# Rescheduled state chain with named slots, split log banks at the start, a three-stage output pipeline, 128-row stores and matrix building moved to GpSimd

A Trainium2 kernel in Tile, reviewed for correctness before it was run.

## The reference

~~~python
import numpy as np
def setup_inputs():
    batch, seq_len, d_model = (16, 2048, 256)
    return {'w': np.random.randn(d_model).astype(np.float32) * 0.1, 'u': np.random.randn(d_model).astype(np.float32), 'k': np.random.randn(batch, seq_len, d_model).astype(np.float32), 'v': np.random.randn(batch, seq_len, d_model).astype(np.float32)}
def reference(w: np.ndarray, u: np.ndarray, k: np.ndarray, v: np.ndarray) -> np.ndarray:
    batch, seq_len, d_model = k.shape
    output = np.zeros_like(v)
    for b in range(batch):
        aa = np.zeros(d_model, dtype=np.float32)
        bb = np.zeros(d_model, dtype=np.float32)
        pp = np.full(d_model, -1e+38, dtype=np.float32)
        for t in range(seq_len):
            kk = k[b, t, :].copy()
            vv = v[b, t, :].copy()
            ww = u + kk
            qq = np.maximum(pp, ww)
            e1 = np.exp(pp - qq)
            e2 = np.exp(ww - qq)
            output[b, t, :] = (e1 * aa + e2 * vv) / (e1 * bb + e2 + 1e-08)
            ww = pp - w + kk
            qq = np.maximum(ww, kk)
            e1 = np.exp(ww - qq)
            e2 = np.exp(kk - qq)
            aa = e1 * aa + e2 * vv
            bb = e1 * bb + e2
            pp = qq
    return output.astype(np.float32)
import numpy as _np_drawn
_drawn = setup_inputs
def setup_inputs():
    _np_drawn.random.seed(64133007)
    return _drawn()
~~~

## The kernel before

This version passed the check below.

~~~python
from contextlib import ExitStack
import concourse.bass as bass
import concourse.tile as tile
from concourse import bass_utils, mybir
from concourse._compat import with_exitstack
F32 = mybir.dt.float32
F32R = mybir.dt.float32r
BF16 = mybir.dt.bfloat16
ALU = mybir.AluOpType
ACT = mybir.ActivationFunctionType
@with_exitstack
def kernel_body(
    ctx: ExitStack,
    tc: tile.TileContext,
    w: bass.AP,
    u: bass.AP,
    k: bass.AP,
    v: bass.AP,
    out: bass.AP,
):
    nc = tc.nc
    pinned = {}
    def K(ins):
        block, e, new = nc.cur_bb.bb, ins.ins.engine, []
        for i in reversed(block.instructions):
            if i.engine == e:
                new.append(i)
                if i.name == pinned.get(e):
                    break
        for a, b in zip(new[1:], new):
            tc.add_manual_dep(b, a.name, mybir.DependencyInfo(
                mybir.DependencyClass.NoSync, mybir.DependencyReason.DATA), reason="order")
        pinned[e] = new[0].name
        return ins
    PE, DVE, SC, POOL, SP = nc.tensor, nc.vector, nc.scalar, nc.gpsimd, nc.sync
    B, T, Dm = k.shape
    HS = 63
    TC = 2 * HS
    T0 = T % TC
    NST = T // TC
    D = 2 * Dm
    GB = T0
    NG = 3
    NH = NG * GB
    AHEAD = 4
    LAG = 10
    RS = 2.0 ** -43
    LNRS = 43 * 0.6931471805599453
    CAP = 68.0
    NEAR = 44.0
    consts = ctx.enter_context(tc.tile_pool(name="consts", bufs=1))
    kpool = ctx.enter_context(tc.tile_pool(name="kpool", bufs=AHEAD))
    vpool = ctx.enter_context(tc.tile_pool(name="vpool", bufs=AHEAD))
    vbpool = ctx.enter_context(tc.tile_pool(name="vbpool", bufs=2))
    ezpool = ctx.enter_context(tc.tile_pool(name="ezpool", bufs=7))
    rpool = ctx.enter_context(tc.tile_pool(name="rpool", bufs=5))
    small = ctx.enter_context(tc.tile_pool(name="small", bufs=2))
    tiny = ctx.enter_context(tc.tile_pool(name="tiny", bufs=1))
    psd = ctx.enter_context(tc.tile_pool(name="psd", bufs=1, space=bass.MemoryType.PSUM))
    psn = ctx.enter_context(tc.tile_pool(name="psn", bufs=1, space=bass.MemoryType.PSUM))
    pst = ctx.enter_context(tc.tile_pool(name="pst", bufs=1, space=bass.MemoryType.PSUM))
    first_phase = ctx.enter_context(ExitStack())
    psx = first_phase.enter_context(tc.tile_pool(name="psx", bufs=1, space=bass.MemoryType.PSUM))
    pairs = []
    for c in range(NST):
        for p in range(4):
            if (c, p) == (0, 2):
                pairs += [(-1, 0), (-1, 1)]
            pairs.append((c, p))
    NP = len(pairs)
    kr_of, vr_of = {}, {}
    def is_head(n):
        return pairs[n][0] < 0
    def tiles_of(n):
        return 1 if pairs[n] == (-1, 1) else 2
    def head_view(x, g):
        b = 6 * g
        e = min(b + 6, B)
        return e - b, x[b:e, 0:T0, :].rearrange("n t d -> t n d")
    def load(n):
        kr = kpool.tile([128, 4, Dm], F32, tag="kr", name="kr")
        vr = vpool.tile([128, 4, Dm], F32, tag="vr", name="vr")
        kr_of[n], vr_of[n] = kr, vr
        c, p = pairs[n]
        if is_head(n):
            if p == 1:
                K(POOL.memset(kr[64:96, 0:2, :], 0.0))
                K(POOL.memset(vr[64:96, 0:2, :], 0.0))
            for t, x in ((kr, k), (vr, v)):
                for g in range(NG):
                    b = 6 * g + 4 * p
                    e = min(b + 2 * tiles_of(n), B)
                    if b < e:
                        K(SP.dma_start(out=t[g * GB:(g + 1) * GB, 0:e - b, :],
                                        in_=x[b:e, 0:T0, :].rearrange("n t d -> t n d")))
        else:
            t0 = T0 + c * TC
            r = min(128, T - t0)
            for t, x, eng in ((kr, k, SP if n <= AHEAD else POOL), (vr, v, SP if n else SC)):
                K(eng.dma_start(
                    out=t[0:r, :, :], in_=x[4 * p:4 * p + 4, t0:t0 + r, :].rearrange("n t d -> t n d")))
    crow = rpool.tile([128, 2, D], F32, tag="rd", name="crow").rearrange("p i (n d) -> p (i n) d", n=2)
    for r, x in ((96, w), (97, u)):
        K(SC.dma_start(out=crow[r:128:2, :, :], in_=bass.AP(
            tensor=x.tensor, offset=x.offset, ap=[[0, 16], [0, 4], list(x.ap[0])])))
    for n in range(2):
        load(n)
    K(SC.preload_act_table_set("natural_log_exp_and_others"))
    def matrix(name, dt, width=128):
        return consts.tile([128, width], dt, tag=name, name=name)
    GE, NE = ALU.is_ge, ALU.not_equal
    def select(ap, cmp, fill, base, cm, n, step):
        K(POOL.affine_select(out=ap, in_=ap, pattern=[[step, n]], compare_op=cmp,
                             fill=fill, base=base, channel_multiplier=cm))
    def fill(ap, value):
        K(DVE.memset(ap.bitcast(F32) if ap.dtype == F32R else ap, value))
    M1, I1, IO, IOh = [matrix(x, F32) for x in ("M1", "I1", "IO", "IOh")]
    cc = matrix("cc", F32, 8)
    K(POOL.memset(cc, 0.0))
    def unit(j, r):
        select(cc[:, j:j + 1], NE, 1.0, r, -1, 1, 0)
    unit(2, TC)
    unit(3, TC + 1)
    K(POOL.memset(M1, -1.0))
    select(M1, GE, 0.0, -1, -1, 128, 1)
    K(POOL.iota(IO[:, 0:TC], pattern=[[0, 2], [1, HS]], base=0, channel_multiplier=0,
                allow_small_or_imprecise_dtypes=True))
    K(POOL.memset(I1, 0.0))
    select(I1, NE, 1.0, 0, -1, 128, 1)
    K(POOL.memset(cc[:, 4:5], 0.5))
    K(POOL.memset(cc[:, 5:6], CAP - LNRS))
    select(cc[:, 4:5], GE, 0.0, -HS, 1, 1, 0)
    select(cc[:, 4:5], GE, 0.0, TC - 1, -1, 1, 0)
    def head_blocks(f):
        fill(f[0:GB, GB:NH], 0.0)
        fill(f[GB:2 * GB, 2 * GB:NH], 0.0)
    NLE, NLZ, NLEh, NLZh = [matrix(x, F32R) for x in ("NLE", "NLZ", "NLEh", "NLZh")]
    def step_matrices(E, Z, rows, N, io):
        cw, cu = cc[:, rows:rows + 1], cc[:, rows + 1:rows + 2]
        K(DVE.scalar_tensor_tensor(E[:, 0:N], io[:, 0:N], cw, M1[:, 0:N], ALU.mult, ALU.add))
        K(DVE.scalar_tensor_tensor(Z[:, 0:N], I1[:, 0:N], cu, E[:, 0:N], ALU.add, ALU.add))
        K(DVE.tensor_scalar(E[:, 0:N], E[:, 0:N], cw, None, ALU.add))
    for f in (NLE, NLZ):
        fill(f[:, TC:128], 0.0)
    step_matrices(NLE, NLZ, 2, TC, IO)
    for f in (NLE, NLZ):
        fill(f[0:HS, HS:TC], 0.0)
    K(DVE.tensor_single_scalar(NLE[96:128, TC:128], cc[96:128, 2:3].broadcast_to([32, 2]),
                               -0.5 * HS, op=ALU.mult))
    fill(NLE[0:HS, TC:TC + 1], 0.5)
    K(DVE.scalar_tensor_tensor(NLE[:, TC + 1:128], cc[:, 2:3], -0.5 * HS, cc[:, 4:5], ALU.mult, ALU.add))
    for n in range(2, AHEAD):
        load(n)
    kms = [consts.tile([128, 4, Dm], F32R, tag=f"km{j}", name=f"km{j}") for j in range(2)]
    for t in kms:
        K(SC.activation(t[96:128, :, :], crow[96:128, :, :], ACT.Copy))
    OHE, OHV, OHhE, OHhV = [matrix(x, BF16, 56) for x in ("OHE", "OHV", "OHhE", "OHhV")]
    def matrices_for_sums():
        for t, x in ((OHE, 8), (OHV, 24)):
            fill(t, 0.0)
            fill(t[0:HS, x:x + 1], 1.0)
            K(DVE.tensor_single_scalar(t[:, x + 8:x + 9], cc[:, 4:5], 2.0, op=ALU.mult))
        K(DVE.tensor_copy(OHE[:, 40:49:8], cc[:, 2:4]))
    def patterns_for_head():
        unit(0, NH)
        unit(1, NH + 1)
        K(POOL.iota(IOh[:, 0:NH], pattern=[[0, NG], [1, GB]], base=0, channel_multiplier=0,
                    allow_small_or_imprecise_dtypes=True))
        K(POOL.memset(OHhE, 0.0))
        K(POOL.memset(OHhV, 0.0))
        for g in range(NG):
            K(POOL.memset(OHhE[g * GB:(g + 1) * GB, 8 + 3 * g:9 + 3 * g], 1.0))
            K(POOL.memset(OHhV[g * GB:(g + 1) * GB, 24 + 3 * g:25 + 3 * g], 1.0))
            select(OHhE[:, 40 + 3 * g:41 + 3 * g], NE, 1.0, NH + g, -1, 1, 0)
    def matrices_for_head():
        step_matrices(NLEh, NLZh, 0, NH, IOh)
        for f in (NLEh, NLZh):
            head_blocks(f)
            fill(f[:, NH:128], 0.0)
        for g in range(NG):
            fill(NLEh[g * GB:(g + 1) * GB, NH + g:NH + g + 1], 0.5)
        K(DVE.tensor_single_scalar(NLEh[96:98, NH:NH + NG], cc[96:98, 0:1].broadcast_to([2, NG]),
                                   -0.5 * GB, op=ALU.mult))
    Id, IdN, Lh, LhN, Lf, LfN = [matrix(x, BF16) for x in ("Id", "IdN", "Lh", "LhN", "Lf", "LfN")]
    def matrices_for_outputs():
        K(DVE.tensor_copy(Id, I1))
        K(DVE.tensor_single_scalar(IdN, I1, RS, op=ALU.mult))
        for t, s in ((Lh, 1.0), (LhN, RS)):
            K(DVE.tensor_single_scalar(t, M1, -s, op=ALU.mult))
            head_blocks(t)
            fill(t[:, NH:128], 0.0)
    def more_matrices_for_outputs():
        Lx = matrix("Lx", F32)
        K(DVE.tensor_scalar(Lx, M1, -1.0, None, ALU.mult))
        fill(Lx[0:HS, HS:TC], 0.0)
        K(DVE.tensor_scalar(Lx[:, 0:HS], Lx[:, 0:HS], cc[:, 2:3], None, ALU.add))
        K(DVE.tensor_scalar(Lx[:, HS:TC], Lx[:, HS:TC], cc[:, 3:4], None, ALU.add))
        fill(Lx[:, TC:128], 0.0)
        K(DVE.tensor_copy(Lf, Lx))
        K(DVE.tensor_single_scalar(LfN, Lx, RS, op=ALU.mult))
    EZ, X_of, KM = {}, {}, {}
    def round_k(n):
        r = NH if is_head(n) else TC
        i = 2 * tiles_of(n)
        if is_head(n):
            KM[n] = rpool.tile([128, 2, D], F32, tag="rd", name="kmh").rearrange(
                "p i (n d) -> p (i n) d", n=2).bitcast(F32R)
            K(SC.activation(KM[n][96:98], crow[96:98], ACT.Copy))
        else:
            KM[n] = kms[n % 2]
        K(DVE.tensor_copy(KM[n][0:r, 0:i, :], kr_of.pop(n)[0:r, 0:i, :]))
    def logs(n):
        kr = NH + 2 if is_head(n) else 128
        X = psx.tile([128, 2, 2, D], F32, tag="X", name="X")
        km = KM.pop(n).rearrange("p (i n) d -> p i (n d)", i=2)
        for q, m in enumerate((NLEh, NLZh) if is_head(n) else (NLE, NLZ)):
            for i in range(tiles_of(n)):
                K(PE.matmul(X[:, q, i, :], m[0:kr, :], km[0:kr, i, :], start=True, stop=True))
        X_of[n] = X
    def ez_of(n):
        j = 2 * (n % 2)
        return EZ[n // 2][:, :, j:j + tiles_of(n), :]
    def exps(n):
        if n % 2 == 0:
            EZ[n // 2] = ezpool.tile([128, 4, 4, D], BF16, tag="ez", name="ez")
        i = tiles_of(n)
        K(SC.activation(ez_of(n)[:, 0:4:2], X_of.pop(n)[:, :, 0:i, :], ACT.Exp))
    VB = {}
    def cast_v(n):
        r = NH if is_head(n) else TC
        i = 2 * tiles_of(n)
        vb = vbpool.tile([128, 4, Dm], BF16, tag="vb", name="vb")
        K(DVE.tensor_copy(vb[0:r, 0:i, :], vr_of.pop(n)[0:r, 0:i, :]))
        VB[n] = vb
    def times_v(n):
        ez = ez_of(n)
        i = tiles_of(n)
        r = NH if is_head(n) else TC
        vb = VB.pop(n).rearrange("p (i n) d -> p i (n d)", i=2)
        K(DVE.tensor_mul(ez[0:r, 1:4:2], ez[0:r, 0:4:2],
                         vb[0:r, 0:i, :].unsqueeze(1).broadcast_to([r, 2, i, D])))
    TOT, SUMS = {}, {}
    def step_of(n):
        return pairs[n][0]
    def group_of(c, j):
        return 2 * j if c == 0 else 1 + 2 * c + j
    first_of, last_of = {}, {}
    for n, (c, p) in enumerate(pairs):
        first_of.setdefault(c, n)
        last_of[c] = n
    def sums(n):
        c = step_of(n)
        head = c < 0
        if n == first_of[c]:
            TOT[c] = psn.tile([128, D], F32, tag="num", name="num")[0:48] if head else pst.tile(
                [48, D], F32, tag="tot", name="tot")
        for i in range(tiles_of(n)):
            for q in range(2):
                x = 2 * pairs[n][1] + i
                m = ((OHE, OHV), (OHhE, OHhV))[head][q][:, 8 - x:56 - x]
                r = (NH + NG if head else 128) if q == 0 else (NH if head else TC)
                K(PE.matmul(TOT[c], m[0:r, :], ez_of(n)[0:r, q, i, :],
                            start=n == first_of[c] and i == 0 and q == 0,
                            stop=n == last_of[c] and i == tiles_of(n) - 1 and q == 1,
                            skip_group_check=True))
    st, AB = {}, {}
    def copy_sums(c):
        ts = small.tile([48, D], F32, tag="ts", name="ts")
        K(SC.activation(ts, TOT.pop(c), ACT.Copy))
        st[c, "ts"] = ts
    def turn_sums(c):
        ts = st.pop((c, "ts"))
        tt = bank("den", [128, 2, D])[:, 0]
        for d in range(4):
            K(PE.matmul(tt[:, 48 * d:48 * d + 48], ts[:, 128 * d:128 * d + 128], I1[0:48, 0:48],
                        start=d == 0, stop=d == 3, skip_group_check=True))
        st[c, "tt"] = tt
    def split_sums(c):
        tt = st.pop((c, "tt"))[:, 0:192].rearrange("p (k r) -> p r k", k=4)
        t = small.tile([128, 6, 32], F32, tag="tsum", name="tsum")
        K(DVE.tensor_copy(t.rearrange("p r (b k) -> p (r b) k", k=4), tt))
        st[c, "t"] = t
    S = consts.tile([128, 2 * NST + 1, 32], F32, tag="S", name="S")
    def state_logs(c):
        if c < 0:
            K(SC.activation(S[:, 0], st[c, "t"][:, 4], ACT.Ln))
            return
        lf = tiny.tile([128, 2, 32], F32, tag="lf", name="lf")
        K(SC.activation(lf, st[c, "t"][:, 4:6], ACT.Ln))
        st[c, "lf"] = lf
    def state_offsets(c):
        lf = st.pop((c, "lf"))
        for h in range(2):
            i = 2 * c + h
            K(DVE.scalar_tensor_tensor(S[:, i + 1], S[:, i], 0.0, lf[:, h], ALU.max, ALU.add))
        near = tiny.tile([128, 3, 32], F32, tag="near", name="near")
        K(DVE.tensor_scalar(near, S[:, 2 * c:2 * c + 3], NEAR, -NEAR, ALU.min, ALU.max))
        st[c, "near"] = near
    def state_weights(c):
        g = small.tile([128, 3, 32], F32, tag="g", name="g")
        if c < 0:
            K(SC.activation(g[:, 0], S[:, 0], ACT.Exp, scale=2.0))
        else:
            w = tiny.tile([128, 2, 32], F32, tag="w", name="w")
            near = st.pop((c, "near"))
            K(SC.activation(w, near[:, 0:2], ACT.Exp, scale=-2.0))
            K(SC.activation(g, near, ACT.Exp, scale=2.0))
            st[c, "w"] = w
        st[c, "g"] = g
    def by_two(x):
        n = list(x.shape)
        return x.unsqueeze(1).broadcast_to([n[0], 2] + n[1:])
    def state_start(c):
        AB[0] = small.tile([128, 2, 2, 32], F32, tag="AB", name="AB")
        t = st.pop((c, "t"))[:, 0:4].rearrange("p (q h) x -> p q h x", q=2)
        K(DVE.scalar_tensor_tensor(AB[0][:, :, 0], by_two(st.pop((c, "g"))[:, 0]), 1.0, t[:, :, 0],
                                   ALU.min, ALU.mult))
    def state_step(c, h):
        if h == 0:
            t = st.pop((c, "t"))[:, 0:4].rearrange("p (q h) x -> p q h x", q=2)
            tb = small.tile([128, 2, 2, 32], F32, tag="tb", name="tb")
            K(DVE.scalar_tensor_tensor(tb, by_two(st.pop((c, "w"))), 1.0, t, ALU.min, ALU.mult))
            st[c, "tb"] = tb
        cur = AB[c]
        if h == 1:
            AB[c + 1] = small.tile([128, 2, 2, 32], F32, tag="AB", name="AB")
        da = tiny.tile([128, 2, 32], F32, tag=f"da{h}", name=f"da{h}")
        K(DVE.tensor_add(da, cur[:, :, h], st[c, "tb"][:, :, h]))
        K(DVE.scalar_tensor_tensor(cur[:, :, 1] if h == 0 else AB[c + 1][:, :, 0], by_two(st[c, "g"][:, h + 1]), 1.0,
                                   da, ALU.min, ALU.mult))
    def inject_logs(c):
        y = tiny.tile([128, 2, 32], F32, tag="y", name="y")
        K(SC.activation(y, AB[c][:, 0], ACT.Ln, scale=RS))
        st[c, "y"] = y
    def inject_weights(c):
        f = tiny.tile([128, 2, 32], F32, tag="phi", name="phi")
        K(SC.activation(f, st.pop((c, "y")), ACT.Exp, scale=-1.0, bias=cc[:, 5:6]))
        st[c, "phi"] = f
    def carries(c):
        ab = tiny.tile([128, 4, 2, 16], BF16, tag="ab16", name="ab16")
        f, f2 = st.pop((c, "phi")), tiny.tile([128, 2, 32], F32, tag="phi2", name="phi2")
        K(DVE.scalar_tensor_tensor(f2, st[c, "g"][:, 0:2], 1.0, f, ALU.max, ALU.min))
        K(DVE.tensor_mul(ab, AB[c].rearrange("p q h (j x) -> p (h j) q x", j=2),
                         f2.rearrange("p h (j x) -> p (h j) x", j=2).unsqueeze(2).broadcast_to([128, 4, 2, 16])))
        st[c, "ab"] = ab
    def turn_carries(c):
        d = bank("den", [128, 2, D])[:, 0]
        K(PE.matmul(d[:, 0:128], st.pop((c, "ab")).rearrange("p m q x -> p (m q x)"), Id, start=True, stop=True))
        st[c, "d"] = d
    def inject(c):
        row = small.tile([128, 128], BF16, tag="row", name="row")
        K(DVE.tensor_copy(row, st.pop((c, "d"))[:, 0:128]))
        for j in range(2):
            for h in range(2):
                p = 64 * h + 32 * j
                K(SP.dma_start(out=EZ[group_of(c, j)][TC + h:TC + h + 1, 0:2, :, :].rearrange(
                                   "o q i (x c) -> o (q i x) c", c=128),
                               in_=row[p:p + 32, :]))
    DEN, RD, NUM = {}, {}, {}
    wide, turn = [], {"den": 0, "num": 0}
    def widen():
        first_phase.close()
        for name, bufs in (("den", 1), ("num", 2)):
            wide.append(ctx.enter_context(tc.tile_pool(name="wide" + name, bufs=bufs, space=bass.MemoryType.PSUM)))
    def bank(tag, shape):
        pools = [psd, wide[0]] if wide and tag == "den" else [psn, wide[1], wide[1]] if wide else [psd if tag == "den" else psn]
        turn[tag] += 1
        return pools[turn[tag] % len(pools)].tile(shape, F32, tag=tag, name=tag)
    def den(n):
        rl, ri = (NH, NH) if is_head(n) else (128, TC)
        d = bank("den", [128, 2, D])
        for m, r, q in (((Lh if is_head(n) else Lf), rl, 0), (Id, ri, 2)):
            for i in range(tiles_of(n)):
                K(PE.matmul(d[:, i, :], m[0:r, :], ez_of(n)[0:r, q, i, :], start=q == 0, stop=q == 2,
                            skip_group_check=True))
        DEN[n] = d
    def recip(n):
        r = NH if is_head(n) else TC
        i = tiles_of(n)
        rd = rpool.tile([128, 2, D], F32, tag="rd", name="rd")
        K(SC.activation(rd[0:r, 0:i, :], DEN.pop(n)[0:r, 0:i, :], ACT.Ln, scale=RS))
        K(SC.activation(rd[0:r, 0:i, :], rd[0:r, 0:i, :], ACT.Exp, scale=-1.0))
        RD[n] = rd
    def num(n, i):
        if i >= tiles_of(n):
            return
        rl, ri = (NH, NH) if is_head(n) else (128, TC)
        d = bank("num", [128, D])
        for m, r, q in (((LhN if is_head(n) else LfN), rl, 1), (IdN, ri, 3)):
            K(PE.matmul(d, m[0:r, :], ez_of(n)[0:r, q, i, :], start=q == 1, stop=q == 3,
                        skip_group_check=True))
        NUM[n, i] = d
    def mult(n, i):
        if i >= tiles_of(n):
            return
        r = NH if is_head(n) else TC
        K(DVE.tensor_mul(RD[n][0:r, i, :], NUM.pop((n, i))[0:r, :], RD[n][0:r, i, :]))
    def store(n):
        o = RD.pop(n).rearrange("p i (n d) -> p (i n) d", n=2)
        if n % 2 == 1:
            EZ.pop(n // 2)
        if is_head(n):
            for g in range(NG):
                b = 6 * g + 4 * pairs[n][1]
                e = min(b + 2 * tiles_of(n), B)
                if b < e:
                    K(POOL.dma_start(out=out[b:e, 0:T0, :].rearrange("n t d -> t n d"),
                                     in_=o[g * GB:(g + 1) * GB, 0:e - b, :]))
        else:
            c, p = pairs[n]
            t0 = T0 + c * TC
            K(POOL.dma_start(out=out[4 * p:4 * p + 4, t0:t0 + TC, :].rearrange("n t d -> t n d"),
                             in_=o[0:TC, :, :]))
    later = {}
    for c in range(-1, NST):
        s = last_of[c]
        work = [(s + 1, "sums", copy_sums), (s + 1, "last", turn_sums)]
        first, second = lambda c: state_step(c, 0), lambda c: state_step(c, 1)
        if c < 0:
            work += [(s + 2, "sums", split_sums), (s + 2, "act", state_logs),
                     (s + 3, "exp", state_weights), (s + 3, "pool", state_start)]
        else:
            work += [(s + 1, "last", split_sums), (s + 2, "first" if c else "exp", state_logs),
                     (s + 2, "sums", state_offsets), (s + 2, "sums", state_weights), (s + 2, "pool", first),
                     (s + 2, "act", inject_logs), (s + 3, "exp", inject_weights),
                     (s + 3, "pool", carries), (s + 3, "last", turn_carries), (s + 3, "last", inject)]
            if c + 1 < NST:
                work.append((s + 4 if c else s + 3, "pool", second))
        for slot, where, f in work:
            later.setdefault((slot, where), []).append((f, c))
    def small_work(n, where):
        for f, c in later.pop((n, where), []):
            f(c)
    for slot, where, f in ((0, "exp", matrices_for_sums), (1, "pool", matrices_for_head),
                           (4, "dve", matrices_for_outputs),
                           (5, "dve", more_matrices_for_outputs)):
        later.setdefault((slot, where), []).append((lambda c, f=f: f(), None))
    patterns_for_head()
    round_k(0)
    logs(0)
    cast_v(0)
    out_at = {n + (LAG - 4 if is_head(n) else LAG): n for n in range(NP)}
    for n in range(NP + LAG + 1):
        q, qp = out_at.get(n), out_at.get(n - 1)
        live, out_q, out_qp = n < NP, q is not None, qp is not None
        if n == NP:
            widen()
        if n + AHEAD < NP:
            load(n + AHEAD)
        small_work(n, "first")
        if live:
            exps(n)
        small_work(n, "exp")
        if 0 < n <= NP:
            sums(n - 1)
        if n + 1 < NP:
            round_k(n + 1)
        small_work(n, "sums")
        if out_qp:
            num(qp, 0)
            if not live:
                num(qp, 1)
        if out_q:
            den(q)
            recip(q)
        if out_qp:
            mult(qp, 0)
            if live:
                num(qp, 1)
        small_work(n, "pool")
        if live:
            times_v(n)
        if out_qp:
            mult(qp, 1)
            store(qp)
        if n + 1 < NP:
            logs(n + 1)
            cast_v(n + 1)
        small_work(n, "dve")
        small_work(n, "act")
        small_work(n, "last")
    assert not later
_INS = ['w', 'u', 'k', 'v']
_OUTS = [((16, 2048, 256), 'float32')]
def kernel(**inputs):
    import numpy as _np
    import concourse.bacc as _bacc
    import concourse.tile as _tile
    from concourse import mybir as _mybir
    from concourse.bass_utils import run_bass_kernel_spmd as _run
    nc = _bacc.Bacc("TRN2", target_bir_lowering=False, num_devices=1)
    arrays, args = {}, []
    for name in _INS:
        a = _np.ascontiguousarray(inputs[name])
        if a.dtype.kind in "iu":
            a = a.astype(_np.int64)
        arrays[f"in_{name}_dram"] = a
        args.append(nc.dram_tensor(f"in_{name}_dram", a.shape, _mybir.dt.from_np(a.dtype), kind="ExternalInput").ap())
    for i, (shape, dtype) in enumerate(_OUTS):
        dt = _mybir.dt.from_np(_np.dtype(dtype))
        args.append(nc.dram_tensor(f"out_{i}_dram", shape, dt, kind="ExternalOutput").ap())
    with _tile.TileContext(nc) as tc:
        kernel_body(tc, *args)
    r = _run(nc, [arrays], core_ids=[0])
    got = tuple(r.results[0][f"out_{i}_dram"] for i in range(len(_OUTS)))
    return got[0]
~~~

## The change

The change shortens the start and the tail of the kernel and smooths the steady state. Each step's small state operations are spread over named slots by a table of plans for the head, first, steady and last steps. The output path becomes three stages: logarithm of the denominator, inversion, then multiply and store. Early trips use two separate log banks so that exponentials can start sooner. Output matrices are built on GpSimd with their last column repeated, so full 128-row tiles can be processed and stored, the two extra rows being rewritten by the next step.

~~~diff
--- before.py
+++ after.py
@@ -43,8 +43,10 @@
     NG = 3
     NH = NG * GB
     AHEAD = 4
     LAG = 10
+    HALVES = 8
+    SHARED = range(2, HALVES)
     RS = 2.0 ** -43
     LNRS = 43 * 0.6931471805599453
     CAP = 68.0
     NEAR = 44.0
@@ -59,9 +61,12 @@
     psd = ctx.enter_context(tc.tile_pool(name="psd", bufs=1, space=bass.MemoryType.PSUM))
     psn = ctx.enter_context(tc.tile_pool(name="psn", bufs=1, space=bass.MemoryType.PSUM))
     pst = ctx.enter_context(tc.tile_pool(name="pst", bufs=1, space=bass.MemoryType.PSUM))
     first_phase = ctx.enter_context(ExitStack())
-    psx = first_phase.enter_context(tc.tile_pool(name="psx", bufs=1, space=bass.MemoryType.PSUM))
+    def log_banks(name):
+        first_phase.close()
+        return first_phase.enter_context(tc.tile_pool(name=name, bufs=1, space=bass.MemoryType.PSUM))
+    psx = [log_banks("psh")]
     pairs = []
     for c in range(NST):
         for p in range(4):
             if (c, p) == (0, 2):
@@ -70,8 +75,10 @@
     NP = len(pairs)
     kr_of, vr_of = {}, {}
     def is_head(n):
         return pairs[n][0] < 0
+    def rows_of(n):
+        return NH if is_head(n) else min(128, T - T0 - pairs[n][0] * TC)
     def tiles_of(n):
         return 1 if pairs[n] == (-1, 1) else 2
     def head_view(x, g):
         b = 6 * g
@@ -95,15 +102,18 @@
                                         in_=x[b:e, 0:T0, :].rearrange("n t d -> t n d")))
         else:
             t0 = T0 + c * TC
             r = min(128, T - t0)
-            for t, x, eng in ((kr, k, SP if n <= AHEAD else POOL), (vr, v, SP if n else SC)):
-                K(eng.dma_start(
+            for t, x in ((kr, k), (vr, v)):
+                K((SP if n < 2 else POOL).dma_start(
                     out=t[0:r, :, :], in_=x[4 * p:4 * p + 4, t0:t0 + r, :].rearrange("n t d -> t n d")))
-    crow = rpool.tile([128, 2, D], F32, tag="rd", name="crow").rearrange("p i (n d) -> p (i n) d", n=2)
+    crow = consts.tile([128, Dm], F32, tag="crow", name="crow")
+    K(DVE.memset(crow[96:128, :], 0.0))
     for r, x in ((96, w), (97, u)):
-        K(SC.dma_start(out=crow[r:128:2, :, :], in_=bass.AP(
-            tensor=x.tensor, offset=x.offset, ap=[[0, 16], [0, 4], list(x.ap[0])])))
+        K(SP.dma_start(out=crow[r:r + 31:30, :], in_=bass.AP(
+            tensor=x.tensor, offset=x.offset, ap=[[0, 2], list(x.ap[0])])))
+    def row_of(a, b):
+        return crow[a:b, :].unsqueeze(1).broadcast_to([b - a, 4, Dm])
     for n in range(2):
         load(n)
     K(SC.preload_act_table_set("natural_log_exp_and_others"))
     def matrix(name, dt, width=128):
@@ -113,8 +123,9 @@
         K(POOL.affine_select(out=ap, in_=ap, pattern=[[step, n]], compare_op=cmp,
                              fill=fill, base=base, channel_multiplier=cm))
     def fill(ap, value):
         K(DVE.memset(ap.bitcast(F32) if ap.dtype == F32R else ap, value))
+    Ir = consts.tile([48, 48], F32R, tag="Ir", name="Ir")
     M1, I1, IO, IOh = [matrix(x, F32) for x in ("M1", "I1", "IO", "IOh")]
     cc = matrix("cc", F32, 8)
     K(POOL.memset(cc, 0.0))
     def unit(j, r):
@@ -152,11 +163,16 @@
     for n in range(2, AHEAD):
         load(n)
     kms = [consts.tile([128, 4, Dm], F32R, tag=f"km{j}", name=f"km{j}") for j in range(2)]
     for t in kms:
-        K(SC.activation(t[96:128, :, :], crow[96:128, :, :], ACT.Copy))
+        K(SC.activation(t[96:128, :, :], row_of(96, 128), ACT.Copy))
+    kmh = [rpool.tile([128, 2, D], F32, tag="rd", name="kmh").rearrange(
+        "p i (n d) -> p (i n) d", n=2).bitcast(F32R) for j in range(2)]
+    for t in kmh:
+        K(SC.activation(t[96:98, :, :], row_of(96, 98), ACT.Copy))
     OHE, OHV, OHhE, OHhV = [matrix(x, BF16, 56) for x in ("OHE", "OHV", "OHhE", "OHhV")]
     def matrices_for_sums():
+        K(DVE.tensor_copy(Ir, I1[0:48, 0:48]))
         for t, x in ((OHE, 8), (OHV, 24)):
             fill(t, 0.0)
             fill(t[0:HS, x:x + 1], 1.0)
             K(DVE.tensor_single_scalar(t[:, x + 8:x + 9], cc[:, 4:5], 2.0, op=ALU.mult))
@@ -180,58 +196,74 @@
         for g in range(NG):
             fill(NLEh[g * GB:(g + 1) * GB, NH + g:NH + g + 1], 0.5)
         K(DVE.tensor_single_scalar(NLEh[96:98, NH:NH + NG], cc[96:98, 0:1].broadcast_to([2, NG]),
                                    -0.5 * GB, op=ALU.mult))
-    Id, IdN, Lh, LhN, Lf, LfN = [matrix(x, BF16) for x in ("Id", "IdN", "Lh", "LhN", "Lf", "LfN")]
+    Id, IdN, Lh, LhN, Lf, LfN, It = [matrix(x, BF16) for x in ("Id", "IdN", "Lh", "LhN", "Lf", "LfN", "It")]
     def matrices_for_outputs():
-        K(DVE.tensor_copy(Id, I1))
-        K(DVE.tensor_single_scalar(IdN, I1, RS, op=ALU.mult))
+        K(POOL.tensor_copy(It, I1))
+        K(POOL.tensor_copy(Id, I1))
+        K(POOL.tensor_copy(Id[:, TC:128], I1[:, TC - 1:TC].broadcast_to([128, 128 - TC])))
+        K(POOL.tensor_scalar(IdN, Id, RS, None, ALU.mult))
+    def matrices_for_outputs_of_head():
         for t, s in ((Lh, 1.0), (LhN, RS)):
-            K(DVE.tensor_single_scalar(t, M1, -s, op=ALU.mult))
-            head_blocks(t)
-            fill(t[:, NH:128], 0.0)
+            K(POOL.tensor_scalar(t, M1, -s, None, ALU.mult))
+            K(POOL.memset(t[0:GB, GB:NH], 0.0))
+            K(POOL.memset(t[GB:2 * GB, 2 * GB:NH], 0.0))
+            K(POOL.memset(t[:, NH:128], 0.0))
     def more_matrices_for_outputs():
         Lx = matrix("Lx", F32)
-        K(DVE.tensor_scalar(Lx, M1, -1.0, None, ALU.mult))
-        fill(Lx[0:HS, HS:TC], 0.0)
-        K(DVE.tensor_scalar(Lx[:, 0:HS], Lx[:, 0:HS], cc[:, 2:3], None, ALU.add))
-        K(DVE.tensor_scalar(Lx[:, HS:TC], Lx[:, HS:TC], cc[:, 3:4], None, ALU.add))
-        fill(Lx[:, TC:128], 0.0)
-        K(DVE.tensor_copy(Lf, Lx))
-        K(DVE.tensor_single_scalar(LfN, Lx, RS, op=ALU.mult))
+        K(POOL.tensor_scalar(Lx, M1, -1.0, None, ALU.mult))
+        K(POOL.memset(Lx[0:HS, HS:TC], 0.0))
+        K(POOL.tensor_scalar(Lx[:, 0:HS], Lx[:, 0:HS], cc[:, 2:3], None, ALU.add))
+        K(POOL.tensor_scalar(Lx[:, HS:TC], Lx[:, HS:TC], cc[:, 3:4], None, ALU.add))
+        K(POOL.tensor_copy(Lx[:, TC:128], Lx[:, TC - 1:TC].broadcast_to([128, 128 - TC])))
+        K(POOL.tensor_copy(Lf, Lx))
+        K(POOL.tensor_scalar(LfN, Lx, RS, None, ALU.mult))
     EZ, X_of, KM = {}, {}, {}
     def round_k(n):
         r = NH if is_head(n) else TC
         i = 2 * tiles_of(n)
         if is_head(n):
-            KM[n] = rpool.tile([128, 2, D], F32, tag="rd", name="kmh").rearrange(
-                "p i (n d) -> p (i n) d", n=2).bitcast(F32R)
-            K(SC.activation(KM[n][96:98], crow[96:98], ACT.Copy))
+            KM[n] = kmh.pop(0)
         else:
             KM[n] = kms[n % 2]
         K(DVE.tensor_copy(KM[n][0:r, 0:i, :], kr_of.pop(n)[0:r, 0:i, :]))
     def logs(n):
         kr = NH + 2 if is_head(n) else 128
-        X = psx.tile([128, 2, 2, D], F32, tag="X", name="X")
+        if n == HALVES:
+            psx[0] = log_banks("psx")
+        if n < HALVES:
+            X = [psx[0].tile([128, 2, D], F32, tag=f"X{q}", name=f"X{q}") for q in range(2)]
+        else:
+            t = psx[0].tile([128, 2, 2, D], F32, tag="X", name="X")
+            X = [t[:, 0], t[:, 1], t]
         km = KM.pop(n).rearrange("p (i n) d -> p i (n d)", i=2)
         for q, m in enumerate((NLEh, NLZh) if is_head(n) else (NLE, NLZ)):
             for i in range(tiles_of(n)):
-                K(PE.matmul(X[:, q, i, :], m[0:kr, :], km[0:kr, i, :], start=True, stop=True))
+                K(PE.matmul(X[q][:, i, :], m[0:kr, :], km[0:kr, i, :], start=True, stop=True))
         X_of[n] = X
     def ez_of(n):
         j = 2 * (n % 2)
         return EZ[n // 2][:, :, j:j + tiles_of(n), :]
     def exps(n):
         if n % 2 == 0:
             EZ[n // 2] = ezpool.tile([128, 4, 4, D], BF16, tag="ez", name="ez")
         i = tiles_of(n)
-        K(SC.activation(ez_of(n)[:, 0:4:2], X_of.pop(n)[:, :, 0:i, :], ACT.Exp))
+        X = X_of.pop(n)
+        if n < HALVES:
+            for q in range(2):
+                K(SC.activation(ez_of(n)[:, 2 * q], X[q][:, 0:i, :], ACT.Exp))
+        else:
+            K(SC.activation(ez_of(n)[:, 0:4:2], X[2][:, :, 0:i, :], ACT.Exp))
     VB = {}
     def cast_v(n):
         r = NH if is_head(n) else TC
         i = 2 * tiles_of(n)
         vb = vbpool.tile([128, 4, Dm], BF16, tag="vb", name="vb")
-        K(DVE.tensor_copy(vb[0:r, 0:i, :], vr_of.pop(n)[0:r, 0:i, :]))
+        if n in SHARED:
+            K(SC.activation(vb[0:r, 0:i, :], vr_of.pop(n)[0:r, 0:i, :], ACT.Copy))
+        else:
+            K(DVE.tensor_copy(vb[0:r, 0:i, :], vr_of.pop(n)[0:r, 0:i, :]))
         VB[n] = vb
     def times_v(n):
         ez = ez_of(n)
         i = tiles_of(n)
@@ -264,16 +296,16 @@
                             stop=n == last_of[c] and i == tiles_of(n) - 1 and q == 1,
                             skip_group_check=True))
     st, AB = {}, {}
     def copy_sums(c):
-        ts = small.tile([48, D], F32, tag="ts", name="ts")
+        ts = small.tile([48, D], F32R, tag="ts", name="ts")
         K(SC.activation(ts, TOT.pop(c), ACT.Copy))
         st[c, "ts"] = ts
     def turn_sums(c):
         ts = st.pop((c, "ts"))
-        tt = bank("den", [128, 2, D])[:, 0]
+        tt = bank("num", [128, D]) if wide else bank("den", [128, 2, D])[:, 0]
         for d in range(4):
-            K(PE.matmul(tt[:, 48 * d:48 * d + 48], ts[:, 128 * d:128 * d + 128], I1[0:48, 0:48],
+            K(PE.matmul(tt[:, 48 * d:48 * d + 48], ts[:, 128 * d:128 * d + 128], Ir,
                         start=d == 0, stop=d == 3, skip_group_check=True))
         st[c, "tt"] = tt
     def split_sums(c):
         tt = st.pop((c, "tt"))[:, 0:192].rearrange("p (k r) -> p r k", k=4)
@@ -287,13 +319,12 @@
             return
         lf = tiny.tile([128, 2, 32], F32, tag="lf", name="lf")
         K(SC.activation(lf, st[c, "t"][:, 4:6], ACT.Ln))
         st[c, "lf"] = lf
-    def state_offsets(c):
-        lf = st.pop((c, "lf"))
-        for h in range(2):
-            i = 2 * c + h
-            K(DVE.scalar_tensor_tensor(S[:, i + 1], S[:, i], 0.0, lf[:, h], ALU.max, ALU.add))
+    def state_offset(c, h):
+        i = 2 * c + h
+        K(DVE.scalar_tensor_tensor(S[:, i + 1], S[:, i], 0.0, st[c, "lf"][:, h], ALU.max, ALU.add))
+    def state_near(c):
         near = tiny.tile([128, 3, 32], F32, tag="near", name="near")
         K(DVE.tensor_scalar(near, S[:, 2 * c:2 * c + 3], NEAR, -NEAR, ALU.min, ALU.max))
         st[c, "near"] = near
     def state_weights(c):
@@ -314,39 +345,43 @@
         AB[0] = small.tile([128, 2, 2, 32], F32, tag="AB", name="AB")
         t = st.pop((c, "t"))[:, 0:4].rearrange("p (q h) x -> p q h x", q=2)
         K(DVE.scalar_tensor_tensor(AB[0][:, :, 0], by_two(st.pop((c, "g"))[:, 0]), 1.0, t[:, :, 0],
                                    ALU.min, ALU.mult))
-    def state_step(c, h):
-        if h == 0:
-            t = st.pop((c, "t"))[:, 0:4].rearrange("p (q h) x -> p q h x", q=2)
-            tb = small.tile([128, 2, 2, 32], F32, tag="tb", name="tb")
-            K(DVE.scalar_tensor_tensor(tb, by_two(st.pop((c, "w"))), 1.0, t, ALU.min, ALU.mult))
-            st[c, "tb"] = tb
-        cur = AB[c]
+    def state_sums(c):
+        t = st.pop((c, "t"))[:, 0:4].rearrange("p (q h) x -> p q h x", q=2)
+        tb = small.tile([128, 2, 2, 32], F32, tag="tb", name="tb")
+        K(DVE.scalar_tensor_tensor(tb, by_two(st.pop((c, "w"))), 1.0, t, ALU.min, ALU.mult))
+        st[c, "tb"] = tb
+    def state_add(c, h):
+        da = tiny.tile([128, 2, 32], F32, tag=f"da{h}", name=f"da{h}")
+        K(DVE.tensor_add(da, AB[c][:, :, h], st[c, "tb"][:, :, h]))
+        st[c, "da"] = da
+    def state_decay(c, h):
         if h == 1:
             AB[c + 1] = small.tile([128, 2, 2, 32], F32, tag="AB", name="AB")
-        da = tiny.tile([128, 2, 32], F32, tag=f"da{h}", name=f"da{h}")
-        K(DVE.tensor_add(da, cur[:, :, h], st[c, "tb"][:, :, h]))
-        K(DVE.scalar_tensor_tensor(cur[:, :, 1] if h == 0 else AB[c + 1][:, :, 0], by_two(st[c, "g"][:, h + 1]), 1.0,
-                                   da, ALU.min, ALU.mult))
+        K(DVE.scalar_tensor_tensor(AB[c][:, :, 1] if h == 0 else AB[c + 1][:, :, 0],
+                                   by_two(st[c, "g"][:, h + 1]), 1.0, st.pop((c, "da")), ALU.min, ALU.mult))
     def inject_logs(c):
         y = tiny.tile([128, 2, 32], F32, tag="y", name="y")
         K(SC.activation(y, AB[c][:, 0], ACT.Ln, scale=RS))
         st[c, "y"] = y
     def inject_weights(c):
         f = tiny.tile([128, 2, 32], F32, tag="phi", name="phi")
         K(SC.activation(f, st.pop((c, "y")), ACT.Exp, scale=-1.0, bias=cc[:, 5:6]))
         st[c, "phi"] = f
+    def carry_weights(c):
+        f, f2 = st.pop((c, "phi")), tiny.tile([128, 2, 32], F32, tag="phi2", name="phi2")
+        K(DVE.scalar_tensor_tensor(f2, st[c, "g"][:, 0:2], 1.0, f, ALU.max, ALU.min))
+        st[c, "phi2"] = f2
     def carries(c):
         ab = tiny.tile([128, 4, 2, 16], BF16, tag="ab16", name="ab16")
-        f, f2 = st.pop((c, "phi")), tiny.tile([128, 2, 32], F32, tag="phi2", name="phi2")
-        K(DVE.scalar_tensor_tensor(f2, st[c, "g"][:, 0:2], 1.0, f, ALU.max, ALU.min))
+        f2 = st.pop((c, "phi2"))
         K(DVE.tensor_mul(ab, AB[c].rearrange("p q h (j x) -> p (h j) q x", j=2),
                          f2.rearrange("p h (j x) -> p (h j) x", j=2).unsqueeze(2).broadcast_to([128, 4, 2, 16])))
         st[c, "ab"] = ab
     def turn_carries(c):
-        d = bank("den", [128, 2, D])[:, 0]
-        K(PE.matmul(d[:, 0:128], st.pop((c, "ab")).rearrange("p m q x -> p (m q x)"), Id, start=True, stop=True))
+        d = bank("num", [128, D]) if wide else bank("den", [128, 2, D])[:, 0]
+        K(PE.matmul(d[:, 0:128], st.pop((c, "ab")).rearrange("p m q x -> p (m q x)"), It, start=True, stop=True))
         st[c, "d"] = d
     def inject(c):
         row = small.tile([128, 128], BF16, tag="row", name="row")
         K(DVE.tensor_copy(row, st.pop((c, "d"))[:, 0:128]))
@@ -373,15 +408,18 @@
             for i in range(tiles_of(n)):
                 K(PE.matmul(d[:, i, :], m[0:r, :], ez_of(n)[0:r, q, i, :], start=q == 0, stop=q == 2,
                             skip_group_check=True))
         DEN[n] = d
-    def recip(n):
-        r = NH if is_head(n) else TC
-        i = tiles_of(n)
-        rd = rpool.tile([128, 2, D], F32, tag="rd", name="rd")
-        K(SC.activation(rd[0:r, 0:i, :], DEN.pop(n)[0:r, 0:i, :], ACT.Ln, scale=RS))
-        K(SC.activation(rd[0:r, 0:i, :], rd[0:r, 0:i, :], ACT.Exp, scale=-1.0))
-        RD[n] = rd
+    def log_den(n, a=0, b=None):
+        r = rows_of(n)
+        b = tiles_of(n) if b is None else b
+        if a == 0:
+            RD[n] = rpool.tile([128, 2, D], F32, tag="rd", name="rd")
+        K(SC.activation(RD[n][0:r, a:b, :], DEN[n][0:r, a:b, :], ACT.Ln, scale=RS))
+    def invert(n, a=0, b=None):
+        r = rows_of(n)
+        b = tiles_of(n) if b is None else b
+        K(SC.activation(RD[n][0:r, a:b, :], RD[n][0:r, a:b, :], ACT.Exp, scale=-1.0))
     def num(n, i):
         if i >= tiles_of(n):
             return
         rl, ri = (NH, NH) if is_head(n) else (128, TC)
@@ -392,9 +430,9 @@
         NUM[n, i] = d
     def mult(n, i):
         if i >= tiles_of(n):
             return
-        r = NH if is_head(n) else TC
+        r = rows_of(n)
         K(DVE.tensor_mul(RD[n][0:r, i, :], NUM.pop((n, i))[0:r, :], RD[n][0:r, i, :]))
     def store(n):
         o = RD.pop(n).rearrange("p i (n d) -> p (i n) d", n=2)
         if n % 2 == 1:
@@ -408,78 +446,109 @@
                                      in_=o[g * GB:(g + 1) * GB, 0:e - b, :]))
         else:
             c, p = pairs[n]
             t0 = T0 + c * TC
-            K(POOL.dma_start(out=out[4 * p:4 * p + 4, t0:t0 + TC, :].rearrange("n t d -> t n d"),
-                             in_=o[0:TC, :, :]))
+            r = rows_of(n)
+            for a, b in ((0, 2), (2, 4)) if n == NP - 1 else ((0, 4),):
+                K(POOL.dma_start(out=out[4 * p + a:4 * p + b, t0:t0 + r, :].rearrange("n t d -> t n d"),
+                                 in_=o[0:r, a:b, :]))
     later = {}
+    def at(slot, where, f, *args):
+        later.setdefault((slot, where), []).append((f, args))
+    def small_work(n, where):
+        for f, args in later.pop((n, where), []):
+            f(*args)
+    PLANS = {
+        "head": ((1, "a0", copy_sums), (1, "p2", turn_sums), (2, "d0", split_sums), (2, "a1", state_logs),
+                 (3, "a0", state_weights), (3, "d4", state_start)),
+        "first": ((1, "a0", copy_sums), (1, "p2", turn_sums), (2, "d0", split_sums), (2, "a0", state_logs),
+                  (2, "d4", state_offset, 0), (2, "d4", state_offset, 1), (2, "d4", state_near),
+                  (2, "a1", state_weights), (3, "d0", state_sums), (3, "d0", state_add, 0),
+                  (3, "d1", state_decay, 0), (3, "a0", inject_logs), (3, "a1", inject_weights),
+                  (4, "d0", carry_weights), (4, "d0", carries), (4, "p0", turn_carries), (4, "d1", inject),
+                  (4, "d4", state_add, 1), (4, "d5", state_decay, 1)),
+        "steady": ((1, "a0", copy_sums), (1, "p2", turn_sums), (2, "d0", split_sums), (2, "a0", state_logs),
+                   (2, "d4", state_offset, 0), (2, "d5", state_offset, 1), (3, "d0", state_near),
+                   (3, "a0", state_weights), (3, "d4", state_sums), (3, "d5", state_add, 0),
+                   (4, "d0", state_decay, 0), (4, "a0", inject_logs), (4, "a0", inject_weights),
+                   (4, "d5", carry_weights), (5, "d0", carries), (5, "p0", turn_carries), (5, "d1", inject),
+                   (5, "d4", state_add, 1), (5, "d5", state_decay, 1)),
+        "last": ((1, "a0", copy_sums), (1, "p1", turn_sums), (1, "d1", split_sums), (1, "a2", state_logs),
+                 (1, "d5", state_offset, 0), (1, "d5", state_offset, 1), (1, "d5", state_near),
+                 (1, "a1", state_weights), (2, "d0", state_sums), (2, "d0", state_add, 0),
+                 (2, "d0", state_decay, 0), (2, "a2", inject_logs), (2, "a2", inject_weights),
+                 (2, "d2", carry_weights), (2, "d2", carries), (2, "p2", turn_carries), (2, "d5", inject)),
+    }
     for c in range(-1, NST):
-        s = last_of[c]
-        work = [(s + 1, "sums", copy_sums), (s + 1, "last", turn_sums)]
-        first, second = lambda c: state_step(c, 0), lambda c: state_step(c, 1)
-        if c < 0:
-            work += [(s + 2, "sums", split_sums), (s + 2, "act", state_logs),
-                     (s + 3, "exp", state_weights), (s + 3, "pool", state_start)]
-        else:
-            work += [(s + 1, "last", split_sums), (s + 2, "first" if c else "exp", state_logs),
-                     (s + 2, "sums", state_offsets), (s + 2, "sums", state_weights), (s + 2, "pool", first),
-                     (s + 2, "act", inject_logs), (s + 3, "exp", inject_weights),
-                     (s + 3, "pool", carries), (s + 3, "last", turn_carries), (s + 3, "last", inject)]
-            if c + 1 < NST:
-                work.append((s + 4 if c else s + 3, "pool", second))
-        for slot, where, f in work:
-            later.setdefault((slot, where), []).append((f, c))
-    def small_work(n, where):
-        for f, c in later.pop((n, where), []):
-            f(c)
-    for slot, where, f in ((0, "exp", matrices_for_sums), (1, "pool", matrices_for_head),
-                           (4, "dve", matrices_for_outputs),
-                           (5, "dve", more_matrices_for_outputs)):
-        later.setdefault((slot, where), []).append((lambda c, f=f: f(), None))
+        for slot, where, f, *args in PLANS["head" if c < 0 else "first" if c == 0 else
+                                           "last" if c + 1 == NST else "steady"]:
+            at(last_of[c] + slot, where, f, c, *args)
+    at(3, "d5", matrices_for_outputs)
+    at(4, "d5", matrices_for_outputs_of_head)
+    at(5, "d5", more_matrices_for_outputs)
     patterns_for_head()
+    matrices_for_sums()
     round_k(0)
     logs(0)
     cast_v(0)
+    matrices_for_head()
     out_at = {n + (LAG - 4 if is_head(n) else LAG): n for n in range(NP)}
-    for n in range(NP + LAG + 1):
-        q, qp = out_at.get(n), out_at.get(n - 1)
-        live, out_q, out_qp = n < NP, q is not None, qp is not None
+    for n in range(NP + LAG + 2):
+        q, qi, qp = out_at.get(n), out_at.get(n - 1), out_at.get(n - 2)
+        live, more, out_q, out_qi, out_qp = n < NP, n + 1 < NP, q is not None, qi is not None, qp is not None
         if n == NP:
             widen()
         if n + AHEAD < NP:
             load(n + AHEAD)
-        small_work(n, "first")
         if live:
             exps(n)
-        small_work(n, "exp")
-        if 0 < n <= NP:
-            sums(n - 1)
-        if n + 1 < NP:
+        small_work(n, "d0")
+        if more:
             round_k(n + 1)
-        small_work(n, "sums")
+        small_work(n, "p0")
         if out_qp:
             num(qp, 0)
             if not live:
                 num(qp, 1)
-        if out_q:
+        small_work(n, "a0")
+        small_work(n, "p1")
+        small_work(n, "d1")
+        if out_qi and qi < NP - 1:
+            invert(qi)
+        small_work(n, "a2")
+        late = n == LAG
+        if out_q and not late:
             den(q)
-            recip(q)
+            if q < NP - 1:
+                log_den(q)
+            else:
+                for i in range(2):
+                    log_den(q, i, i + 1)
+                    invert(q, i, i + 1)
         if out_qp:
             mult(qp, 0)
             if live:
                 num(qp, 1)
-        small_work(n, "pool")
+        small_work(n, "d2")
+        if more:
+            cast_v(n + 1)
+        small_work(n, "d3")
+        if more:
+            logs(n + 1)
         if live:
             times_v(n)
+        if live:
+            sums(n)
+        if late:
+            den(q)
+            log_den(q)
+        small_work(n, "p2")
+        small_work(n, "d4")
         if out_qp:
             mult(qp, 1)
             store(qp)
-        if n + 1 < NP:
-            logs(n + 1)
-            cast_v(n + 1)
-        small_work(n, "dve")
-        small_work(n, "act")
-        small_work(n, "last")
+        small_work(n, "d5")
+        small_work(n, "a1")
     assert not later
 _INS = ['w', 'u', 'k', 'v']
 _OUTS = [((16, 2048, 256), 'float32')]
 def kernel(**inputs):
~~~

## The check

The check is the build for the chip, then a run in the instruction-level simulator with its race detector on. The run must end, and the outputs must be finite and agree with the reference within bounds. The ways it can end:

A. it passes
B. a data race: two accesses to the same memory (SBUF, PSUM or DRAM) that nothing orders, a PSUM bank conflict among them
C. a semaphore race: a wait that different increments can meet, or an increment or clear that is not ordered with a wait and can change what the wait sees
D. deadlock or hang: instructions wait on each other for ever, whether the build finds the cycle, the simulator stops, or the run times out
E. NaN or inf turns up in an output or on the way
F. wrong values: finite, but they differ from the reference by more than the check allows
G. a read of memory that was never written or still holds another tile's data, or an access out of bounds
H. the build refuses the kernel: no space, an operand or instruction that the hardware rules do not allow, or a check of the builder such as low-precision accumulation
I. the chip stops the program with an error

## The review, before the run

Sizes: T0=32, TC=126, NST=16, NP=66. `last_of[-1]`=3 and `last_of[c]`=5+4c. `K` fixes the order on each engine. Tile derives dependencies from traced order, so the slot order inside the loop decides what every read sees.

**Least trusted: the "first" plan.** For c=0 every offset is added to 5. The plan holds `(3, "d1", state_decay, 0), (3, "a0", inject_logs)`, both in trip 8. The loop body calls `small_work(n, "a0")`, then "p1", then `small_work(n, "d1")`, so `inject_logs(0)` is traced before `state_decay(0, 0)`.
- `inject_logs` reads `AB[c][:, 0]`, which is q=0 with both halves h=0 and h=1.
- `state_start` in trip 6 wrote only `AB[0][:, :, 0]`, half 0. Half 1, `AB[c][:, :, 1]`, is written only by `state_decay(0, 0)`.
- Traced this way, the pair becomes write-after-read: the decay waits for the logarithm.
- `AB[0]` is the first tile of its tag, so its half 1 was never written and the simulator holds NaN there.
- `Ln` then gives NaN in `y[:, 1]`, and `phi` follows. If min propagates NaN, it continues through `phi2`, the carries and EZ row 127 into den and num for step 0.

The other plans are in order. "steady" has the decay in (4,"d0") and the logarithm in (4,"a0"). "last" has (2,"d0") and (2,"a2"). The old code also ran the first state step before `inject_logs`.

**Checked safe**
- PSUM is 2 (den) + 1 (num) + 1 (tot) + 4 (X0/X1, later X, later wide) = 8 banks. `log_banks("psx")` opens at `logs(8)` in trip 7, after `exps(7)`.
- SBUF comes to about 199.2 KiB per partition, below the roughly 208 KiB that the Trainium skill's "SBUF — State Buffer" page gives as usable.
- EZ: group m is last read in trip 2m+13. Group m+7 is first written in trip 2m+14, so seven slots just fit.
- rd: the two `kmh` tiles finish with `logs(3)` in trip 2, and the first `log_den` is in trip 8. Each RD lives about three trips against five slots.
- den before widening: carry, sum and denominator tiles each have their reader traced before the next writer. `inject` at "d1" precedes `den(q)`, and `split_sums` at the next "d0" precedes the next write.
- num after widening: three slots rotate.
- kr and vr with four slots: `round_k(n)` and `cast_v(n)` precede `load(n+4)`. For vb, two slots cover `cast_v(n+1)` before `times_v(n)`.
- No deadlock was found.
- `crow`: w lands on rows 96 and 126, u on 97 and 127, and the rest of 96–127 is zeroed. This matches the `unit` rows.
- Carries use the true identity `It`. `Id` and `Lx` repeat column 125, so denominator rows 126 and 127 are positive and finite.
- `turn_sums` sets start only at d=0, into disjoint columns of one bank. Float32r there costs little accuracy.

**Second doubt: overlapping output rows.** For c<15 a store writes 128 rows, two of them belonging to step c+1. While trips are live, store(n+4) follows `num(n+4,1)`, then `den(n+6)`, then `log_den(n+5)`. That last one reuses the rd slot of store(n), so the order holds.
After `widen()` there are two den buffers and both num calls precede den. Stores 58–61 against 62–65 then rely on Tile tracking DRAM writes. The skill's "DMA: Bandwidth & Descriptors" page says a shared queue does not order completions. This would arise long after trip 8.

The unwritten half of `AB[0]` should surface first, as NaN out of the `Ln`. The alternative is that the tool names the unwritten read itself.

A 5%, B 5%, C 1%, D 2%, E 50%, F 3%, G 31%, H 2%, I 1%.

Forecast: E

## The result

The version read memory that it had not written, or went out of bounds.

~~~text
RuntimeError: Attempt to read data for sbuf tensor AB_414 (id: 72) accessed memory that's partially uninitialized
~~~

## The repair

A later version passed the same check. Against the failing version:

~~~diff
--- before.py
+++ after.py
@@ -448,8 +448,8 @@
             c, p = pairs[n]
             t0 = T0 + c * TC
             r = rows_of(n)
-            for a, b in ((0, 2), (2, 4)) if n == NP - 1 else ((0, 4),):
-                K(POOL.dma_start(out=out[4 * p + a:4 * p + b, t0:t0 + r, :].rearrange("n t d -> t n d"),
+            for a, b, eng in ((0, 2, POOL), (2, 4, SP)) if n == NP - 1 else ((0, 4, POOL),):
+                K(eng.dma_start(out=out[4 * p + a:4 * p + b, t0:t0 + r, :].rearrange("n t d -> t n d"),
                                  in_=o[0:r, a:b, :]))
     later = {}
     def at(slot, where, f, *args):
@@ -472,7 +472,7 @@
                    (4, "d0", state_decay, 0), (4, "a0", inject_logs), (4, "a0", inject_weights),
                    (4, "d5", carry_weights), (5, "d0", carries), (5, "p0", turn_carries), (5, "d1", inject),
                    (5, "d4", state_add, 1), (5, "d5", state_decay, 1)),
-        "last": ((1, "a0", copy_sums), (1, "p1", turn_sums), (1, "d1", split_sums), (1, "a2", state_logs),
+        "last": ((1, "a0", copy_sums), (1, "p1", turn_sums), (1, "p1", split_sums), (1, "a2", state_logs),
                  (1, "d5", state_offset, 0), (1, "d5", state_offset, 1), (1, "d5", state_near),
                  (1, "a1", state_weights), (2, "d0", state_sums), (2, "d0", state_add, 0),
                  (2, "d0", state_decay, 0), (2, "a2", inject_logs), (2, "a2", inject_weights),
@@ -509,9 +509,9 @@
             num(qp, 0)
             if not live:
                 num(qp, 1)
+        small_work(n, "d1")
         small_work(n, "a0")
         small_work(n, "p1")
-        small_work(n, "d1")
         if out_qi and qi < NP - 1:
             invert(qi)
         small_work(n, "a2")
~~~

## Which parts matter

Each of these was run through the same check:

- only the part of the repair at lines 451 to 452 (from `for a, b in ((0, 2), (2, 4)) if n == NP - 1 else ((0, 4),):`) of the failing version: read memory that it had not written, or went out of bounds, as before
- only the part of the repair at lines 475 to 475 (from `"last": ((1, "a0", copy_sums), (1, "p1", turn_sums), (1, "d1", split_s`) of the failing version: deadlocked ("DeadlockException: Deadlock detected! / Tile num_3090 (needed by I-3091, InstMatmult from kernel.py::307) is waiting for a slot of tag 'num' (without tag= or offset=, a tile's tag is its name) of pool 'psn' (bufs=1); all of that tag's slots are held by num_3080. / If the tiles on a line above must be live at the same time, raise bufs= for their tag or give some of them another tag.")
- the repair without its part at lines 451 to 452 (from `for a, b in ((0, 2), (2, 4)) if n == NP - 1 else ((0, 4),):`) of the failing version: passed the check
- the repair without its part at lines 512 to 514 (from `small_work(n, "a0")`) of the failing version: deadlocked ("DeadlockException: Deadlock detected! / Tile num_3090 (needed by I-3091, InstMatmult from kernel.py::307) is waiting for a slot of tag 'num' (without tag= or offset=, a tile's tag is its name) of pool 'psn' (bufs=1); all of that tag's slots are held by num_3080. / If the tiles on a line above must be live at the same time, raise bufs= for their tag or give some of them another tag.")

## Why

**The fault.** The "first" plan, for c=0, holds `(3, "d1", state_decay, 0), (3, "a0", inject_logs)`. With `last_of[0]` = 5, both fall in trip 8. The plan lists the decay first, but the loop body decides the order, and in the failing version it runs:

`small_work(n, "a0")`, `small_work(n, "p1")`, `small_work(n, "d1")`.

So `inject_logs(0)` is traced before `state_decay(0, 0)`.

`inject_logs` reads `AB[c][:, 0]`, which covers q=0 and both halves h. Up to then only `state_start`, in trip 6, has written the tile, and only `AB[0][:, :, 0]`. Half 1 of `AB[0]` is first written by `state_decay(0, 0)`. Dependencies follow the traced order, so the decay waits for the logarithm instead of feeding it. The `Ln` therefore reads a tile that is half written, which fits "sbuf tensor AB_414 ... partially uninitialized". The number 414 was not counted out. The "steady" and "last" plans place decay and logarithm in the right order.

**What cures it.** The repair moves `small_work(n, "d1")` ahead of "a0". In trip 8 the decay is now traced before the `Ln`, which waits for it. This is a cure: the missing value is written before it is read.

**Why the "last" plan must change too.** For c=15 the plan had `(1, "p1", turn_sums), (1, "d1", split_sums)` in trip 66. With "d1" first, `split_sums` would pop `st[c, "tt"]` before `turn_sums` sets it. By the code that is a missing key while tracing (the reordering alone was not run). Putting `split_sums` in "p1" restores the order.

**The deadlock runs.** With `split_sums` in "p1" but "d1" still after it, trip 66 is traced as follows:
1. At "p0", `turn_carries(14)` takes a `num` tile. There were 107 earlier `bank("num")` calls, so this is turn 108, and 108 % 3 = 0 selects `psn`.
2. `num(qp, 0)` and `num(qp, 1)` take turns 109 and 110.
3. `copy_sums(15)` follows at "a0".
4. At "p1", `turn_sums(15)` takes turn 111, which is `psn` again. Then `split_sums(15)` is traced.
5. At "d1", `inject(14)` copies `turn_carries(14)`'s tile into `row`.

The holder is the tile of step 1 and the waiter is the tile of step 4. The holder is freed only by the copy in step 5. `K` pins that DVE copy behind `split_sums(15)`, which needs the result of `turn_sums(15)`, which waits for the slot.

The numbers agree if tiles and instructions share one counter. From `num_3080` there are one matmul, two `num` tiles with two matmuls each, then `ts` and its copy. The next tile is `num_3090` and its matmul is I-3091. Line 307 is the matmul in `turn_sums`.

In the failing version, "d1" of trip 66 ran `inject(14)` before `split_sums(15)`, so this cycle was absent. In the repaired version `inject(14)` comes before "p1". These two runs stop at the deadlock and leave the trip 8 order as it was.

**Unrelated.** The part at 451 to 452, which sends half of the last store through SP, fails as before on its own. The repair passes without it.

**Not settled.** What follows the unwritten read, had the simulator gone on, is not shown.

## On a chip

By the code it could do harm on a chip: nothing stops the read, so `Ln` would take whatever bytes the SBUF slot held. The result reaches `phi` and then the carry weight for half 1 of step 0, which may become too small or too large, or may come out right where `phi` does not bind in the `ALU.min`. No chip run is shown.

## The review in hindsight

The review named the cause exactly, then chose E while the run ended in G. The deciding step was setting the plan entries for c=0 against the slot order of the loop body: "`inject_logs(0)` is traced before `state_decay(0, 0)`". It then matched the range read by `AB[c][:, 0]` against the one half that `state_start` writes.

The slip is in the last step: "The unwritten half of `AB[0]` should surface first, as NaN out of the `Ln`." That assumes the simulator lets an unwritten operand through and objects only to the result. The review mentioned the alternative, "that the tool names the unwritten read itself", and gave it 31%. Its own chain puts the read of unwritten bytes one step before any instruction produces a NaN, so a check on reads, if there is one, must fire first.

Its second doubt, the overlapping output rows, is answered by the runs as far as this check goes. The repair without the store change still writes those rows through POOL, and it passed.

## What to carry to other kernels

When work is moved into a table of named slots, sort each plan by the order in which the loop body visits the slots, not by the order of the table, and set every read of a partly written tile against the writers traced before it. When the slots are then reordered, recheck every other plan that uses them: here the "last" plan had to change together with the loop. When engine order is pinned, also check that the instruction which frees a PSUM slot is not placed behind one that needs the slot's next tile.
